# A change to a kernel

A Trainium2 kernel in Tile for eight cores. Each change is traced through the code before it is run; then its result is given, and at the end why.

## The inputs

From the reference program:

~~~python
D_MODEL = 1024
BATCH = 1
SEQ = 1024
DEPTH = 2
N_A_LAYERS = DEPTH // 2
N_B_LAYERS = DEPTH - N_A_LAYERS
MEM_TOKENS = 256
MEM_HEADS = 4
MEM_HEAD_DIM = 64
MEM_WIDTH = MEM_HEADS * MEM_HEAD_DIM
CONV_CH = D_MODEL - MEM_WIDTH
CONV_WIDTH = 31
MIX_WIDTH_A = CONV_CH + MEM_WIDTH
SB_HEADS = 4
SB_HEAD_DIM = 128
SB_WIDTH = SB_HEADS * SB_HEAD_DIM
MIX_WIDTH_B = SB_WIDTH + MEM_WIDTH
Q_BLOCK = 128
N_GROUPS = 4
EXPERTS_PER_GROUP = 4
EXPERT_TOP_K = 2
EXPERT_HIDDEN = D_MODEL // 8
EPS = 1e-6
kernel_name = "yoco_conformer_stickbreak_hmoe"
~~~

The reference program's inputs, by name, type and shape, before any split over the cores:

~~~text
x: bfloat16 [1, 1024, 1024]
mem: bfloat16 [1, 256, 1024]
mem_norm_g: bfloat16 [1024]
mix_norm_g: bfloat16 [2, 1024]
ffn_norm_g: bfloat16 [2, 1024]
w_in_a: bfloat16 [1, 1024, 1792]
conv_w: bfloat16 [1, 31, 768]
conv_ln_g: bfloat16 [1, 768]
conv_ln_b: bfloat16 [1, 768]
w_out_a: bfloat16 [1, 1024, 1024]
w_in_b: bfloat16 [1, 1024, 768]
sb_q_norm_g: bfloat16 [1, 128]
w_out_b: bfloat16 [1, 768, 1024]
kv_norm_g: bfloat16 [1024]
w_kv: bfloat16 [1024, 1024]
sb_k_norm_g: bfloat16 [128]
w_mem_kv: bfloat16 [2, 1024, 512]
mem_q_norm_g: bfloat16 [2, 64]
mem_k_norm_g: bfloat16 [2, 64]
router_g_w: bfloat16 [2, 1024, 4]
router_g_b: bfloat16 [2, 4]
router_e_w: bfloat16 [2, 4, 1024, 4]
router_e_b: bfloat16 [2, 4, 4]
moe_w_in: bfloat16 [2, 4, 4, 1024, 256]
moe_w_down: bfloat16 [2, 4, 4, 128, 1024]
~~~

## The kernel

This version passes the check below. Parts that the changes do not touch are left out, as marked.

~~~python
import numpy as np
import ml_dtypes
from concourse import mybir
import concourse.bass as bass
BF = mybir.dt.bfloat16
F32 = mybir.dt.float32
ACT = mybir.ActivationFunctionType
OP = mybir.AluOpType
AX = mybir.AxisListType
G8 = [list(range(8))]
ALL8 = ("core_a", "core_b", "hbm")
EPS = 1e-6
# ... lines 13 to 20 left out
def _consts():
# ... lines 22 to 37 left out
    c["ioc"] = np.broadcast_to(a(32) - 128.0, (128, 32))
    c["dm0"] = (t[:, None] < a(64)[None, :]).astype(float)
    c["dm1"] = (t[:, None] < 64 + a(64)[None, :]).astype(float)
    off, parts, o = {}, [], 0
    for k, v in c.items():
        off[k] = (o, v.shape[1])
        o += v.shape[1]
        parts.append(v)
    return np.concatenate(parts, 1).astype(ml_dtypes.bfloat16), off
def kernel(tc, ins, outs):
    nc = tc.nc
    V, S, T, P, SP = nc.vector, nc.scalar, nc.tensor, nc.gpsimd, nc.sync
    carr, coff = _consts()
# ... lines 51 to 59 stand in the diff
        SP.dma_start(out=xs[:], in_=ins["x"][0])
        cst = wp.tile([128, carr.shape[1]], BF, name="cst")
        SP.dma_start(out=cst[:], in_=cdram[:, :])
# ... lines 63 to 125 stand in the diff
            red = "reduce" in kw
            with tc.collective(replica_groups=G8, shared_outs=[out], shared_ins=[in_] if red else [], sems=1) as cc:
                inc = cc.remote_dma_broadcast_einops(out, in_, remote_sem=cc.sems[0], **kw)
                cc.wait_inc(cc.sems[0], inc, acquire=[out], acquire_for_writing=[in_] if red else [])
        def rsqrt(out, ss, n, width=1):
            t = small([128, width], name="rsq%d" % width)
            V.tensor_scalar(t[:], ss, 1.0 / n, EPS, OP.mult, OP.add)
            P.tensor_tensor(out, t[:], eps1[:, 0:width], OP.pow)
        def row_rstd(x_ap, n):
            junk = small([128, 1024], BF, name="junk", bufs=1)
            ss = small([128, 1], name="ss")
            S.activation(junk[:, 0:n], x_ap, ACT.Square, accum_out=ss[:])
            r_ = small([128, 1], name="rstd")
            rsqrt(r_[:], ss[:], n)
            return r_
        def transpose8(dst, src, gain=None, n=8, eng=None):
            b = bank(BF)
            for k in range(n):
                T.transpose(b[:, 128 * k:128 * k + 128], src[:, 128 * k:128 * k + 128], C("ident"))
            bv = b[:, 0:128 * n].rearrange("p (k t) -> p k t", k=n)
            if gain is None:
                h = n // 2
                V.tensor_copy(dst[:, 0:h], bv[:, 0:h])
# ... lines 149 to 164 stand in the diff
        V.tensor_copy(gT[:, 0:62], gb[:, 0:62])
        def gain(nm):
            o, n = grow[nm]
            return gT[:, o:o + n]
        def split_gain(hi, lo, w, nm):
            g_ = gain(nm)
            V.tensor_tensor(hi, w[:], g_.unsqueeze(2).to_broadcast([128, 8, hi.shape[2]]), OP.mult)
            for k in range(8):
                V.scalar_tensor_tensor(lo[:, k], w[:, k], g_[:, k:k + 1], hi[:, k], OP.mult, OP.subtract)
        wag = wa[:].rearrange("p k a n -> p k (a n)")
        V.tensor_tensor(wag, wa[:].rearrange("p k a n -> p k (a n)"), gain("mix0").unsqueeze(2).to_broadcast([128, 8, 192]), OP.mult)
        clh = wp.tile([128, 12], F32, name="clh")
        o_, _ = grow["clg"]
        V.tensor_scalar(clh[:], gT[:, o_:o_ + 12], 0.5, None, OP.mult)
        sbg = wp.tile([128, 1], F32, name="sbg")
        V.scalar_tensor_tensor(sbg[:], gain("sbq"), float(128 ** -0.5), gain("sbk"), OP.mult, OP.mult)
        mT = small([128, 2, 8, 128], BF, name="mT", bufs=1, tag="moexT")
# ... lines 182 to 189 left out
        for b in range(2):
            for k in range(8):
                for j in range(2):
                    T.matmul(mb[:, 128 * b:128 * b + 128], lhsT=mT[:, b, k, :], rhs=wmh[:, j, k],
# ... lines 194 to 196 left out
        for b in range(2):
            S.activation(mjk[:], mb[:, 128 * b:128 * b + 64], ACT.Square, scale=rm[:, b:b + 1], accum_out=mss[:, b:b + 1])
# ... lines 199 to 206 left out
        for b in range(2):
            V.scalar_tensor_tensor(mkf[:, b], mb[:, 128 * b:128 * b + 64], mrs[:, b:b + 1], mgp[:], OP.mult, OP.mult)
            split(mkf[:, b], mkv[:, b, 0], mkv[:, b, 1])
            V.tensor_scalar(mvf[:, b], mb[:, 128 * b + 64:128 * b + 128], rm[:, b:b + 1], None, OP.mult)
# ... lines 211 to 222 stand in the diff
            kz = wp.tile([128, 4, 2, 256], BF, name="kz%d" % l, tag="kz")
            vz = wp.tile([128, 4, 2, 2 - l, 128], BF, name="vz%d" % l, tag="vz")
            P.memset(kz[:], 0.0)
            P.memset(vz[:], 0.0)
            for pr in range(2):
                b_ = bank(BF)
                for j in range(2):
                    for b in range(2):
                        kin = small([128, 2, 64], BF, name="kin")
                        P.tensor_copy(kin[:], mall[:, 4 * l + 2 * pr:4 * l + 2 * pr + 2, b, j, :])
                        T.transpose(b_[:, 256 * j + 128 * b:256 * j + 128 * b + 128], kin[:].rearrange("p a n -> p (a n)"), C("ident"))
                for hh in range(2):
                    sl = slice(64 * hh, 64 * hh + 64)
                    V.tensor_copy(kz[sl, 2 * pr + hh], b_[sl, 0:512].rearrange("p (j m) -> p j m", j=2))
# ... lines 237 to 243 stand in the diff
            S.activation(sq[:], qb.rearrange("p (h d) -> p h d", h=4), ACT.Square, scale=rtok)
            ss = small([128, 4], name="mqss")
            V.tensor_reduce(ss[:], sq[:], AX.X, OP.add)
            rq = small([128, 4], name="mqr")
            rsqrt(rq[:], ss[:], 64, 4)
            V.tensor_scalar(rq[:], rq[:], rtok, None, OP.mult)
            tb = bank(BF)
            for j in range(2):
                for pr in range(2):
# ... lines 253 to 258 stand in the diff
                for n, (i, j) in enumerate(((0, 0), (0, 1), (1, 0))):
                    T.matmul(sb[h // 2][:, 256 * (h % 2):256 * (h % 2) + 256], lhsT=qT[:, i, h // 2, :], rhs=kz[:, h, j, :],
# ... lines 261 to 265 left out
            pe = small([128, 4, 256], BF, name="mpe", bufs=1)
            sm = small([128, 4], name="msum")
            for h in range(4):
                S.activation(pe[:, h], sb[h // 2][:, 256 * (h % 2):256 * (h % 2) + 256], ACT.Exp,
                             bias=nb[:, h:h + 1], scale=rq[:, h:h + 1], accum_out=sm[:, h:h + 1])
            rs = small([128, 4], name="mrec")
            V.reciprocal(rs[:], sm[:])
# ... lines 273 to 278 stand in the diff
            for pr in range(2):
                todo = [(2 * pr + hh, b, j) for hh in range(2) for b in range(2) for j in range(2 - l)]
                for i, (h, b, j) in enumerate(todo):
                    T.matmul(ob[:, 128 * pr:128 * pr + 128], lhsT=vz[:, h, b, j, :], rhs=pT[:, 2 * h + b, :],
                             start=(i == 0), stop=(i == len(todo) - 1))
            ov = ob[:, 0:256].rearrange("p (a t) -> p a t", a=2)
            if dlo is None:
# ... lines 286 to 301 stand in the diff
        for g in range(3):
            T.matmul(eb[:, 36 * g:36 * g + 36], lhsT=wbd[:, g].rearrange("p s c -> p (s c)"), rhs=C("E")[0:124, :], start=True, stop=True)
        V.tensor_copy(wr[:], eb[:, 0:108].rearrange("p (g j) -> p g j", g=3))
        for g in range(3):
            V.tensor_tensor(tw[:, g], C("cm").unsqueeze(1).to_broadcast([128, 36, 32]),
# ... lines 307 to 332 stand in the diff
        for i in range(2):
            cb = bank()
            for g in range(3):
                for m in range(9):
                    T.matmul(cb[:, 128 * g:128 * g + 128], lhsT=up[:, g, bass.ds(8 - m + i, 128, 2)],
                             rhs=tw[:, g, 4 * m:4 * m + 4, :].rearrange("p a c -> p (a c)"), start=(m == 0), stop=(m == 8))
            for g in range(3):
# ... lines 340 to 345 stand in the diff
            V.bn_stats(st[:, i], lf[:, 384 * i:384 * i + 384])
        mv = small([128, 2], name="bmv")
# ... lines 348 to 351 left out
        V.tensor_scalar(ln[:], lf, mv[:, 0:1], lr[:], OP.subtract, OP.mult)
        lb = bank(BF)
        for k in range(6):
# ... lines 355 to 366 stand in the diff
            for i in range(2):
                V.tensor_tensor(xout[:, 512 * i:512 * i + 512], bs[i][:], xin[:, 512 * i:512 * i + 512], OP.add)
        x1 = ap.tile([128, 1024], F32, name="x1", tag="x1")
        out_proj([(mixA[:, k, :], k if k < 8 else k - 2) for k in (6, 7, 8, 9, 0, 1, 2, 3, 4, 5)], woa, xs, x1)
        wi1 = wp.tile([128, 2, 8, 256], BF, name="wi1", tag="wqh")
        wd1 = wp.tile([128, 2, 1024], BF, name="wd1", tag="wq")
# ... lines 373 to 397 stand in the diff
            V.tensor_scalar(goh[:], lg[:, 0:4], gm[:], -1.0, OP.is_ge, OP.add)
            me = small([128, 4, 4], name="mel")
            V.scalar_tensor_tensor(me[:], goh[:].unsqueeze(2).to_broadcast([128, 4, 4]), 1e30,
                                   lg[:, 4:20].rearrange("p (g e) -> p g e", g=4), OP.mult, OP.add)
# ... lines 402 to 405 left out
            V.tensor_scalar(m2[:], mef, t8[:, 1:2], None, OP.is_ge)
            pb = bank()
# ... lines 408 to 429 stand in the diff
            eg = small([128, 4], name="eg")
            sg = small([128, 2], name="sg")
            S.activation(eg[:], lg[:, 0:4], ACT.Exp, bias=ngm[:, 0:1], accum_out=sg[:, 0:1])
            ee = small([128, 16], name="ee")
            S.activation(ee[:], mef, ACT.Exp, bias=ngm[:, 1:2])
            em = small([128, 16], name="em")
            V.tensor_tensor(em[:], ee[:], m2[:], OP.mult)
            V.tensor_reduce(sg[:, 1:2], em[:], AX.X, OP.add)
            sp_ = small([128, 1], name="sgp")
            V.scalar_tensor_tensor(sp_[:], sg[:, 0:1], 2.0, sg[:, 1:2], OP.mult, OP.mult)
            ri = small([128, 1], name="sgr")
# ... lines 441 to 492 stand in the diff
                k = 4 * hf + kk
                for j in range(2):
                    T.matmul(tb2[:, 128 * kk:128 * kk + 128], lhsT=x2s[:, j, 128 * k:128 * k + 128], rhs=C("ident"), start=(j == 0), stop=(j == 1))
            for kk in range(4):
                k = 4 * hf + kk
                tk = tb2[:, 128 * kk:128 * kk + 128]
                for dst, nm in ((sT, "kv"), (h2T, "mix1")):
                    S.activation(dst[:, 0, k], tk, ACT.Copy, scale=gain(nm)[:, k:k + 1])
# ... lines 501 to 512 stand in the diff
            S.activation(sq[:], b_[:].rearrange("p (h d) -> p h d", h=4), ACT.Square, scale=r2[:])
            ss = small([128, 4], name="hss")
            V.tensor_reduce(ss[:], sq[:], AX.X, OP.add)
            rq = small([128, 4], name="hrs")
            rsqrt(rq[:], ss[:], 128, 4)
            V.tensor_scalar(rq[:], rq[:], r2[:], None, OP.mult)
            o = small([128, 4, 128], BF, name=nm, bufs=1)
            V.tensor_tensor(o[:], b_[:].rearrange("p (h d) -> p h d", h=4), rq[:].unsqueeze(2).to_broadcast([128, 4, 128]), OP.mult)
            tb_ = bank(BF)
            for h in range(4):
                T.transpose(tb_[:, 128 * h:128 * h + 128], o[:, h], C("ident"))
            return tb_[:, 0:512].rearrange("p (h t) -> p h t", h=4)
        kt = head_norm(kb, "khat")
        for s in range(2):
            (S.copy if s else V.tensor_copy)(snd[:, :, s, 0:128], kt)
        qt = head_norm(qb, "qhat")
        for s in range(2):
            V.tensor_scalar(snd[:, :, s, 128:192], qt[:, :, 64 * s:64 * s + 64], sbg[:], None, OP.mult)
# ... lines 531 to 546 stand in the diff
            for b in mem:
                o = place[b][1]
                n = 64 * (8 - b)
                T.matmul(zb[:, o:o + n], lhsT=rca[:, b, 0:128], rhs=rca[:, b:8, 128:192], start=True, stop=True)
            S.activation(sp[:, bkx, 0:wid[bkx]], zb[:, 0:wid[bkx]], ACT.Softplus)
            S.activation(un[:, bkx, 0:wid[bkx]], zb[:, 0:wid[bkx]], ACT.Softplus, scale=-1.0)
# ... lines 553 to 559 stand in the diff
            for b in mem:
                o = place[b][1]
                n = 64 * (8 - b)
                T.matmul(rvb[:, o:o + n], lhsT=C("ident"), rhs=un[:, bkx, o:o + n], start=True, stop=False)
                for b2 in range(7, b, -1):
                    x_, y_ = place[b2]
                    n2 = 64 * (8 - b2)
                    T.matmul(rvb[:, o + n - n2:o + n], lhsT=C("ones"), rhs=sp[:, x_, y_:y_ + n2], start=False, stop=False)
                T.matmul(rvb[:, o:o + n], lhsT=C("us"), rhs=sp[:, bkx, o:o + n], start=False, stop=True)
            S.activation(wt[:, bkx, 0:wid[bkx]], rvb[:, 0:wid[bkx]], ACT.Exp, scale=-1.0)
            for b in mem:
                o = place[b][1]
                V.tensor_tensor(wt[:, bkx, o:o + 64], wt[:, bkx, o:o + 64], dmk[:], OP.mult)
        for b in range(8):
            x_, y_ = place[b]
            n = 64 * (8 - b)
            T.matmul(atb[:, 512 - n:512], lhsT=rca[:, b, 192:320], rhs=wt[:, x_, y_:y_ + n], start=(b == 0), stop=(b == 7), skip_group_check=True)
        ao = ap.tile([128, 8, 64], BF, name="ao")
        V.tensor_copy(ao[:], atb[:].rearrange("p (r t) -> p r t", r=8))
        art = ap.tile([128, 8, 64], BF, name="art")
        collective(art[:], ao[:], rearrange="R p S f -> S p R f")
        x3 = ap.tile([128, 1024], F32, name="x3", tag="x1")
        out_proj([(mixB[:, k, :], 4 + k) for k in range(2)] + [(art[:, 2 * k:2 * k + 2, :].rearrange("p a t -> p (a t)"), k) for k in range(4)], wob, x2, x3)
# ... lines 583 to 590 stand in the diff
~~~

## The check

Each version is built for the chip and then run in the instruction-level simulator with its race detector on. The run must end, and the outputs must be finite and agree with the reference within bounds. A version can fail by a data race, a semaphore race, a deadlock, NaN or inf, wrong values, a read of memory that it has not written, or a refusal by the build. The simulator fills memory that was never written with NaN and refuses most reads of bytes that still belong to an earlier tile. Tile gives a tile its slot at its first write; tiles of one tag take their slots in the order in which the code first writes them, while other ready work may be reordered; a deadlock over slots is found when the kernel is built.

## Change 1, to the kernel above

~~~diff
--- before.py
+++ after.py
@@ -51,9 +51,11 @@
     cdram = nc.inline_tensor(carr, name="kconsts")
     pid = nc.sync.partition_id()
     with tc.sbuf_pool(name="w", bufs=1) as wp, tc.sbuf_pool(name="a", bufs=1) as ap, \
-            tc.sbuf_pool(name="tmp", bufs=2) as tp, tc.psum_pool(name="ps", bufs=8) as pp:
+            tc.sbuf_pool(name="tmp", bufs=2) as tp, tc.psum_pool(name="ps", bufs=4) as pp:
         def bank(dt=F32, shape=None):
             return pp.tile([128, 512] if dt == F32 else [128, 1024], dt, name="bk", tag="bk")
+        def acc():
+            return pp.tile([128, 512], F32, name="acc", tag="acc")
         def small(shape, dt=F32, name="sm", bufs=2, tag=None):
             return tp.tile(shape, dt, name=name, tag=tag or name, bufs=bufs)
         xs = ap.tile([128, 1024], BF, name="xs")
@@ -63,63 +65,57 @@
         def C(k):
             o, n = coff[k]
             return cst[:, o:o + n]
-        gr = wp.tile([64, 128], BF, name="gr")
-        grow = {}
-        r = 0
-        for nm, src, n in (
-            ("mix0", ins["mix_norm_g"][0], 8), ("mix1", ins["mix_norm_g"][1], 8),
-            ("ffn0", ins["ffn_norm_g"][0], 8), ("ffn1", ins["ffn_norm_g"][1], 8),
-            ("kv", ins["kv_norm_g"], 8), ("memn", ins["mem_norm_g"], 8),
-            ("clg", ins["conv_ln_g"][0], 6), ("clb", ins["conv_ln_b"][0], 6),
-            ("sbq", ins["sb_q_norm_g"][0], 1), ("sbk", ins["sb_k_norm_g"], 1),
-        ):
-            S.dma_start(out=gr[r:r + n, :], in_=src.rearrange("(k p) -> k p", p=128))
-            grow[nm] = (r, n)
-            r += n
-        rb = wp.tile([128, 2, 20], BF, name="rb")
-        for l in range(2):
-            S.dma_start(out=rb[:, l, 0:4], in_=ins["router_g_b"][l:l + 1, :].to_broadcast([128, 4]))
-            S.dma_start(out=rb[:, l, 4:20], in_=ins["router_e_b"][l:l + 1].rearrange("o g e -> o (g e)").to_broadcast([128, 16]))
+        memt = ap.tile([128, 2, 1024], BF, name="memt", tag="t4a")
+        SP.dma_start(out=memt[:], in_=ins["mem"][0].rearrange("(b p) d -> p b d", p=128))
         wbd = wp.tile([124, 3, 4, 32], BF, name="wbd")
         P.memset(wbd[:], 0.0)
-        for s in range(4):
-            S.dma_start(out=wbd[31 * s:31 * s + 31, :, s, :], in_=ins["conv_w"][0].rearrange("j (g c) -> j g c", g=3))
+        gr = wp.tile([64, 128], BF, name="gr")
+        grow = {"mix0": (0, 8), "mix1": (8, 8), "ffn0": (16, 8), "ffn1": (24, 8), "kv": (32, 8), "memn": (40, 8),
+                "clg": (48, 6), "clb": (54, 6), "sbq": (60, 1), "sbk": (61, 1)}
+        for r0, src in ((0, ins["mix_norm_g"].rearrange("l (k p) -> (l k) p", p=128)), (40, ins["mem_norm_g"].rearrange("(k p) -> k p", p=128)),
+                        (16, ins["ffn_norm_g"].rearrange("l (k p) -> (l k) p", p=128)), (32, ins["kv_norm_g"].rearrange("(k p) -> k p", p=128)),
+                        (48, ins["conv_ln_g"][0].rearrange("(k p) -> k p", p=128)), (54, ins["conv_ln_b"][0].rearrange("(k p) -> k p", p=128)),
+                        (60, ins["sb_q_norm_g"][0:1, :]), (61, ins["sb_k_norm_g"].rearrange("(k p) -> k p", p=128))):
+            SP.dma_start(out=gr[r0:r0 + src.shape[0], :], in_=src)
         wa = wp.tile([128, 8, 2, 96], BF, name="wa")
         win = ins["w_in_a"][0].rearrange("(k p) n -> p k n", p=128)
         SP.dma_start(out=wa[:, :, 0, :], in_=win[:, :, bass.ds(pid * 96, 96)])
         SP.dma_start(out=wa[:, :, 1, :], in_=win[:, :, bass.ds(pid * 96 + 768, 96)])
-        memt = ap.tile([128, 2, 1024], BF, name="memt", tag="t4a")
-        SP.dma_start(out=memt[:], in_=ins["mem"][0].rearrange("(b p) d -> p b d", p=128))
         wmk = wp.tile([128, 8, 2, 64], BF, name="wmk")
         lsel, hsel = pid // 4, pid % 4
+        wmkv = ins["w_mem_kv"].rearrange("l (k p) n -> p (l k) n", p=128)
+        for kv in range(2):
+            SP.dma_start(out=wmk[:, :, kv, :], in_=wmkv[:, bass.ds(lsel * 8, 8), bass.ds(hsel * 64 + 256 * kv, 64)])
         mg = wp.tile([128, 2, 64], BF, name="mg")
         for i, nm in enumerate(("mem_q_norm_g", "mem_k_norm_g")):
             SP.dma_start(out=mg[:, i, :], in_=ins[nm][bass.ds(lsel, 1), :].to_broadcast([128, 64]))
-        wmkv = ins["w_mem_kv"].rearrange("l (k p) n -> p (l k) n", p=128)
-        for kv in range(2):
-            SP.dma_start(out=wmk[:, :, kv, :], in_=wmkv[:, bass.ds(lsel * 8, 8), bass.ds(hsel * 64 + 256 * kv, 64)])
-        rw = wp.tile([128, 2, 8, 20], BF, name="rw")
-        for l in range(2):
-            SP.dma_start(out=rw[:, l, :, 0:4], in_=ins["router_g_w"][l].rearrange("(k p) n -> p k n", p=128))
-            for g in range(4):
-                SP.dma_start(out=rw[:, l, :, 4 + 4 * g:8 + 4 * g], in_=ins["router_e_w"][l, g].rearrange("(k p) n -> p k n", p=128))
+        for s in range(4):
+            P.dma_start(out=wbd[31 * s:31 * s + 31, :, s, :], in_=ins["conv_w"][0].rearrange("j (g c) -> j g c", g=3))
         wq0 = wp.tile([128, 8, 256], BF, name="wq0", tag="wq")
         SP.dma_start(out=wq0[:], in_=win[:, :, 1536:1792])
+        rb = wp.tile([128, 2, 20], BF, name="rb")
+        rw = wp.tile([128, 2, 8, 20], BF, name="rw")
+        gfr = [wp.tile([128, 1024], BF, name="gfr0", tag="gfr")]
         woa = wp.tile([128, 8, 1024], BF, name="woa", tag="wo")
-        SP.dma_start(out=woa[:], in_=ins["w_out_a"][0].rearrange("(k p) n -> p k n", p=128))
-        wi, wd = [], []
         wi0 = wp.tile([128, 2, 8, 256], BF, name="wi0")
         wd0 = wp.tile([128, 2, 1024], BF, name="wd0")
+        wkv = wp.tile([128, 8, 1024], BF, name="wkv")
+        wib = wp.tile([128, 8, 768], BF, name="wib")
         wi, wd = [wi0], [wd0]
-        def load_moe(l):
-            for e in range(2):
-                SP.dma_start(out=wi[l][:, e], in_=ins["moe_w_in"][l, 0, e].rearrange("(k p) n -> p k n", p=128))
-            SP.dma_start(out=wd[l][:], in_=ins["moe_w_down"][l, 0].rearrange("e p n -> p e n"))
-        load_moe(0)
-        wkv = wp.tile([128, 8, 1024], BF, name="wkv")
-        SP.dma_start(out=wkv[:], in_=ins["w_kv"].rearrange("(k p) n -> p k n", p=128))
-        wib = wp.tile([128, 8, 768], BF, name="wib")
-        SP.dma_start(out=wib[:], in_=ins["w_in_b"][0].rearrange("(k p) n -> p k n", p=128))
+        def gated(src, *parts):
+            for dst, in_ in parts:
+                c_ = dst
+                while len(c_.shape) > 2:
+                    c_ = c_[:, 0]
+                P.tensor_copy(c_[0:1, 0:1], src)
+            for dst, in_ in parts:
+                SP.dma_start(out=dst, in_=in_)
+        def moe_parts(l):
+            return [(wi[l][:, e], ins["moe_w_in"][l, 0, e].rearrange("(k p) n -> p k n", p=128)) for e in range(2)] + \
+                [(wd[l][:], ins["moe_w_down"][l, 0].rearrange("e p n -> p e n"))]
+        def row_parts(w, src, step):
+            v = src.rearrange("(k p) n -> p k n", p=128)
+            return [(w[:, k:k + step], v[:, k:k + step]) for k in range(0, v.shape[1], step)]
         eps1 = wp.tile([128, 8], F32, name="mhalf")
         P.memset(eps1[:], -0.5)
         def collective(out, in_, **kw):
@@ -149,16 +145,27 @@
                 S.copy(dst[:, h:n], bv[:, h:n])
             else:
                 V.tensor_tensor(dst[:], bv, gain.unsqueeze(2).to_broadcast([128, n, 128]), OP.mult)
+        identf = wp.tile([128, 128], F32, name="identf")
+        V.tensor_copy(identf[:], C("ident"))
         def split(src, hi, lo, eng=V):
             S.copy(hi, src)
             eng.tensor_tensor(lo, src, hi, OP.subtract)
-        hT = ap.tile([128, 8, 128], BF, name="hT0", tag="hT")
-        transpose8(hT, xs)
-        hall = ap.tile([128, 8, 8, 128], BF, name="hall", tag="big16")
-        collective(hall[:], hT[:], repeat="R p k t -> S p R k t")
+        hTx = ap.tile([128, 1026], BF, name="hT0")
+        hT = hTx[:, 0:1024].rearrange("p (k t) -> p k t", k=8)
+        hb_ = bank(BF)
+        for k in range(8):
+            T.transpose(hb_[:, 128 * k:128 * k + 128], xs[:, 128 * k:128 * k + 128], C("ident"))
+        V.tensor_copy(hTx[:, 0:512], hb_[:, 0:512])
+        V.tensor_copy(hTx[:, 512:1024], hb_[:, 512:1024])
         rx = row_rstd(xs[:], 1024)
-        rall = ap.tile([128, 8, 1], F32, name="rall")
-        collective(rall[:], rx[:], repeat="R p f -> S p R f")
+        V.tensor_copy(hTx[:, 1024:1025], rx[:])
+        V.tensor_tensor(hTx[:, 1025:1026], rx[:], hTx[:, 1024:1025], OP.subtract)
+        hall = ap.tile([128, 8, 1026], BF, name="hall", tag="big16")
+        hl2 = [hall[:, :, 0:512], hall[:, :, 512:1026]]
+        with tc.collective(replica_groups=G8, shared_outs=hl2, sems=2) as cc:
+            incs = [cc.remote_dma_broadcast_einops(hl2[i], hTx[:, 512 * i:512 + 514 * i], remote_sem=cc.sems[i], repeat="R p f -> S p R f") for i in range(2)]
+            for i in range(2):
+                cc.wait_inc(cc.sems[i], incs[i], acquire=[hl2[i]])
         gT = wp.tile([128, 64], F32, name="gT")
         gb = bank(BF)
         T.transpose(gb[:, 0:62], gr[0:62, :], C("ident")[0:62, 0:62])
@@ -211,12 +218,19 @@
             split(mvf[:, b], mkv[:, b, 2], mkv[:, b, 3])
         mall = ap.tile([128, 8, 2, 4, 64], BF, name="mall", tag="mall")
         collective(mall[:].rearrange("p r b f n -> p r (b f n)"), mkv[:].rearrange("p b f n -> p (b f n)"), repeat="R p f -> S p R f")
-        rwh = wp.tile([128, 2, 8, 2, 20], BF, name="rwh")
+        gated(hall[0:1, 0, 1024:1025], *row_parts(woa, ins["w_out_a"][0], 4))
+        SP.dma_start(out=rb[:, :, 0:4], in_=ins["router_g_b"][:, :].unsqueeze(0).to_broadcast([128, 2, 4]))
         for l in range(2):
-            rf = small([128, 8, 20], name="rf")
-            P.tensor_tensor(rf[:], rw[:, l], gain("ffn%d" % l).unsqueeze(2).to_broadcast([128, 8, 20]), OP.mult)
-            P.tensor_copy(rwh[:, l, :, 0, :], rf[:])
-            P.tensor_tensor(rwh[:, l, :, 1, :], rf[:], rwh[:, l, :, 0, :], OP.subtract)
+            SP.dma_start(out=rb[:, l, 4:20], in_=ins["router_e_b"][l:l + 1].rearrange("o g e -> o (g e)").to_broadcast([128, 16]))
+            if l == 0:
+                SP.dma_start(out=gfr[0][:], in_=ins["ffn_norm_g"][0:1, :].to_broadcast([128, 1024]))
+            SP.dma_start(out=rw[:, l, :, 0:4], in_=ins["router_g_w"][l].rearrange("(k p) n -> p k n", p=128))
+            for g in range(4):
+                SP.dma_start(out=rw[:, l, :, 4 + 4 * g:8 + 4 * g], in_=ins["router_e_w"][l, g].rearrange("(k p) n -> p k n", p=128))
+        gated(mall[0:1, 0, 0, 0, 0:1], *moe_parts(0))
+        rwf = wp.tile([128, 2, 8, 20], F32, name="rwf")
+        for l in range(2):
+            P.tensor_tensor(rwf[:, l], rw[:, l], gain("ffn%d" % l).unsqueeze(2).to_broadcast([128, 8, 20]), OP.mult)
         memk = [None, None]
         memv = [None, None]
         def prep_mem(l):
@@ -237,7 +251,6 @@
                     P.tensor_copy(vz[:, 2 * pr + hh, :, :, 64 * hh:64 * hh + 64], mall[:, 4 * l + 2 * pr + hh, :, 2:4 - l, :])
             memk[l], memv[l] = kz, vz
         def mem_attn(l, qb, rtok, dst, dlo=None):
-            kz, vz = memk[l], memv[l]
             qs = small([128, 2, 256], BF, name="mqs", bufs=1)
             split(qb, qs[:, 0], qs[:, 1])
             sq = small([128, 4, 64], name="msq", bufs=1)
@@ -253,6 +266,8 @@
                     T.transpose(tb[:, 256 * j + 128 * pr:256 * j + 128 * pr + 128], qs[:, j, 128 * pr:128 * pr + 128], C("ident"))
             qT = small([128, 2, 2, 128], BF, name="mqT", bufs=1)
             V.tensor_copy(qT[:], tb[:, 0:512].rearrange("p (j a t) -> p j a t", j=2, a=2))
+            yield
+            kz, vz = memk[l], memv[l]
             sb = [bank(), bank()]
             mx = small([128, 4], name="mmx")
             for h in range(4):
@@ -273,6 +288,7 @@
             pn = small([128, 4, 256], BF, name="mpn", bufs=1)
             for h in range(4):
                 V.tensor_scalar(pn[:, h], pe[:, h], rs[:, h:h + 1], None, OP.mult)
+            yield
             pT = small([128, 8, 128], BF, name="mpT", bufs=1)
             transpose8(pT, pn[:].rearrange("p h m -> p (h m)"))
             ob = bank()
@@ -286,16 +302,16 @@
                 V.tensor_copy(dst, ov)
             else:
                 split(ov, dst, dlo)
+            yield
         wqh = wp.tile([128, 2, 8, 256], BF, name="wqh", tag="wqh")
         split_gain(wqh[:, 0], wqh[:, 1], wq0, "mix0")
         qab = bank()
         for k in range(8):
             for j in range(2):
                 T.matmul(qab[:, 0:256], lhsT=hT[:, k, :], rhs=wqh[:, j, k, :], start=(k == 0 and j == 0), stop=(k == 7 and j == 1))
-        prep_mem(0)
         mixA = ap.tile([128, 10, 128], BF, name="mixA")
-        mem_attn(0, qab[:, 0:256], rx[:], mixA[:, 6:8, :], mixA[:, 8:10, :])
-        prep_mem(1)
+        mem0 = mem_attn(0, qab[:, 0:256], rx[:], mixA[:, 6:8, :], mixA[:, 8:10, :])
+        next(mem0)
         tw = wp.tile([128, 3, 36, 32], BF, name="tw", tag="w8")
         eb = bank()
         wr = small([128, 3, 36], BF, name="wr")
@@ -307,26 +323,35 @@
                             wr[:, g].unsqueeze(2).to_broadcast([128, 36, 32]), OP.mult)
         up = ap.tile([128, 3, 264], BF, name="up")
         P.memset(up[:, :, 0:8], 0.0)
+        rall = small([128, 8], name="rall")
+        V.tensor_tensor(rall[:].unsqueeze(2), hall[:, :, 1024:1025], hall[:, :, 1025:1026], OP.add)
+        rh = small([128, 8], name="rhalf")
+        V.tensor_scalar(rh[:], rall[:], 0.5, None, OP.mult)
+        pmr = small([128, 8, 4], name="pmr", bufs=1)
+        V.tensor_tensor(pmr[:], C("pm").unsqueeze(1).to_broadcast([128, 8, 4]), rall[:].unsqueeze(2).to_broadcast([128, 8, 4]), OP.mult)
+        pbs = [acc() for _ in range(4)]
         ub = [bank(), bank()]
-        rh = small([128, 8], name="rhalf")
-        V.tensor_scalar(rh[:], rall[:].rearrange("p r o -> p (r o)"), 0.5, None, OP.mult)
-        pmr = small([128, 8, 4], name="pmr", bufs=1)
-        V.tensor_tensor(pmr[:], C("pm").unsqueeze(1).to_broadcast([128, 8, 4]), rall[:].to_broadcast([128, 8, 4]), OP.mult)
+        def uproj(s, half):
+            for k in range(4 * half, 4 * half + 4):
+                T.matmul(pbs[s // 2][:, 192 * (s % 2):192 * (s % 2) + 192], lhsT=hall[:, s, 128 * k:128 * k + 128], rhs=wag[:, k, :],
+                         start=(k == 0 and s % 2 == 0), stop=(k == 7), skip_group_check=True)
         for s in range(8):
-            pb = bank()
-            for k in range(8):
-                T.matmul(pb[:, 0:192], lhsT=hall[:, s, k, :], rhs=wag[:, k, :], start=(k == 0), stop=(k == 7))
+            uproj(s, 0)
+        prep_mem(0)
+        for s in range(8):
+            uproj(s, 1)
+            pb = pbs[s // 2][:, 192 * (s % 2):192 * (s % 2) + 192]
             th = small([128, 96], BF, name="glut")
             S.activation(th[:], pb[:, 96:192], ACT.Tanh, scale=rh[:, s:s + 1])
             cg = small([128, 3, 1, 32], BF, name="gluc")
             V.scalar_tensor_tensor(cg[:].rearrange("p g o c -> p (g o c)"), th[:], 1.0, pb[:, 0:96], OP.add, OP.mult)
             cmk = small([128, 3, 4, 32], BF, name="glum", bufs=2)
-            for g in range(3):
-                V.tensor_tensor(cmk[:, g], cg[:, g].to_broadcast([128, 4, 32]),
-                                pmr[:, s].unsqueeze(2).to_broadcast([128, 4, 32]), OP.mult)
+            V.tensor_tensor(cmk[:], cg[:].to_broadcast([128, 3, 4, 32]),
+                            pmr[:, s:s + 1].unsqueeze(3).to_broadcast([128, 3, 4, 32]), OP.mult)
             for g in range(3):
                 dst = ub[0][:, 256 * g + 32 * s:256 * g + 32 * s + 32] if g < 2 else ub[1][:, 32 * s:32 * s + 32]
                 T.matmul(dst, lhsT=cmk[:, g].rearrange("p s c -> p (s c)"), rhs=C("sel"), start=True, stop=True)
+        next(mem0)
         S.copy(up[:, 0:2, 8:264], ub[0][:].rearrange("p (g t) -> p g t", g=2))
         V.tensor_copy(up[:, 2, 8:264], ub[1][:, 0:256])
         cv = ap.tile([128, 2, 4, 96], BF, name="cv")
@@ -340,6 +365,9 @@
                 (S.copy if g % 2 else V.tensor_copy)(cv[:, i, :, 32 * g:32 * g + 32], cb[:, 128 * g:128 * g + 128].rearrange("p (a c) -> p a c", a=4))
         lnx = ap.tile([128, 8, 96], BF, name="lnx")
         collective(lnx[:], cv[:].rearrange("q i p c -> q (i p) c"), rearrange="R (S t) a c -> S (t a) R c")
+        next(mem0)
+        prep_mem(1)
+        gated(lnx[0:1, 0, 0:1], *row_parts(wkv, ins["w_kv"], 4))
         lf = lnx[:].rearrange("p r c -> p (r c)")
         st = small([128, 2, 6], name="bst")
         for i in range(2):
@@ -355,12 +383,17 @@
             T.transpose(lb[:, 128 * k:128 * k + 128], ln[:, 128 * k:128 * k + 128], C("ident"))
         lth = small([128, 6, 128], BF, name="lth", bufs=1)
         ly = small([128, 6, 128], BF, name="ly", bufs=1)
-        for k in range(6):
-            S.activation(lth[:, k], lb[:, 128 * k:128 * k + 128], ACT.Tanh, scale=clh[:, k:k + 1], bias=clh[:, 6 + k:7 + k])
-            V.tensor_scalar(ly[:, k], lb[:, 128 * k:128 * k + 128], clh[:, k:k + 1], clh[:, 6 + k:7 + k], OP.mult, OP.add)
-        V.scalar_tensor_tensor(mixA[:, 0:6, :], lth[:], 1.0, ly[:], OP.add, OP.mult)
+        for h in range(2):
+            sl = slice(3 * h, 3 * h + 3)
+            V.tensor_tensor(ly[:, sl], lb[:, 384 * h:384 * h + 384].rearrange("p (k t) -> p k t", k=3),
+                            clh[:, 3 * h:3 * h + 3].unsqueeze(2).to_broadcast([128, 3, 128]), OP.mult)
+            V.tensor_tensor(ly[:, sl], ly[:, sl], clh[:, 6 + 3 * h:9 + 3 * h].unsqueeze(2).to_broadcast([128, 3, 128]), OP.add)
+            S.activation(lth[:, sl], ly[:, sl], ACT.Tanh)
+        for h in range(2):
+            sl = slice(3 * h, 3 * h + 3)
+            V.scalar_tensor_tensor(mixA[:, sl, :], lth[:, sl], 1.0, ly[:, sl], OP.add, OP.mult)
         def out_proj(order, w, xin, xout):
-            bs = [bank(), bank()]
+            bs = [acc(), acc()]
             for n, (lhs, k) in enumerate(order):
                 for i in range(2):
                     T.matmul(bs[i][:], lhsT=lhs, rhs=w[:, k, 512 * i:512 * i + 512], start=(n == 0), stop=(n == len(order) - 1))
@@ -373,25 +406,31 @@
         wi.append(wi1)
         wd.append(wd1)
         wob = wp.tile([128, 6, 1024], BF, name="wob", tag="wo")
-        SP.dma_start(out=wob[:], in_=ins["w_out_b"][0].rearrange("(k p) n -> p k n", p=128))
-        load_moe(1)
         def moe(l, xin, emit):
-            rr = row_rstd(xin[:], 1024)
+            xTf = small([128, 8, 128], F32, name="moexT", bufs=1)
+            ss = small([128, 2], name="moess")
+            for hf in range(2):
+                junk = small([128, 1024], BF, name="junk", bufs=1)
+                S.activation(junk[:, 0:512], xin[:, 512 * hf:512 * hf + 512], ACT.Square, accum_out=ss[:, hf:hf + 1])
+                b = bank()
+                for k in range(4):
+                    T.transpose(b[:, 128 * k:128 * k + 128], xin[:, 512 * hf + 128 * k:512 * hf + 128 * k + 128], identf[:])
+                V.tensor_copy(xTf[:, 4 * hf:4 * hf + 4], b[:].rearrange("p (k t) -> p k t", k=4))
+            st_ = small([128, 1], name="moest")
+            V.tensor_scalar(st_[:], ss[:, 0:1], ss[:, 1:2], 1.0 / 1024, OP.add, OP.mult)
+            V.tensor_scalar(st_[:], st_[:], EPS, None, OP.add)
+            rr = small([128, 1], name="moerr")
+            P.tensor_tensor(rr[:], st_[:], eps1[:, 0:1], OP.pow)
             xn = small([128, 1024], BF, name="moexn", bufs=1)
-            V.tensor_scalar(xn[:], xin[:], rr[:], None, OP.mult)
-            xl = small([128, 1024], BF, name="moexl", bufs=1)
-            V.scalar_tensor_tensor(xl[:], xin[:], rr[:], xn[:], OP.mult, OP.subtract)
-            xT = small([128, 2, 8, 128], BF, name="moexT", bufs=1)
-            transpose8(xT[:, 0], xn)
-            transpose8(xT[:, 1], xl)
             lgb = bank()
-            for j in range(2):
-                for k in range(8):
-                    T.matmul(lgb[:, 0:40], lhsT=xT[:, j, k, :], rhs=rwh[:, l, k].rearrange("p a n -> p (a n)"),
-                             start=(k == 0 and j == 0), stop=(k == 7 and j == 1))
+            for k in range(8):
+                T.matmul(lgb[:, 0:20], lhsT=xTf[:, k, :], rhs=rwf[:, l, k], start=(k == 0), stop=(k == 7))
             lg = small([128, 20], name="lg")
-            V.tensor_tensor(lg[:], lgb[:, 0:20], rb[:, l], OP.add)
-            V.tensor_tensor(lg[:], lg[:], lgb[:, 20:40], OP.add)
+            V.scalar_tensor_tensor(lg[:], lgb[:, 0:20], rr[:], rb[:, l], OP.mult, OP.add)
+            for hf in range(2):
+                xr = small([128, 512], F32, name="moexr", bufs=1)
+                S.activation(xr[:], xin[:, 512 * hf:512 * hf + 512], ACT.Copy, scale=rr[:])
+                P.tensor_tensor(xn[:, 512 * hf:512 * hf + 512], xr[:], gfr[l][:, 512 * hf:512 * hf + 512], OP.mult)
             gm = small([128, 1], name="gmx")
             V.tensor_reduce(gm[:], lg[:, 0:4], AX.X, OP.max)
             goh = small([128, 4], name="goh")
@@ -408,22 +447,29 @@
             T.matmul(pb[:, 0:16], lhsT=C("tl"), rhs=m2[:], start=True, stop=True)
             pos = small([128, 16], BF, name="pos")
             V.scalar_tensor_tensor(pos[:], m2[:], -128.0, pb[:, 0:16], OP.mult, OP.add)
-            sh = small([128, 16, 32], BF, name="shot", bufs=1)
-            V.tensor_tensor(sh[:], C("ioc").unsqueeze(1).to_broadcast([128, 16, 32]),
-                            pos[:].unsqueeze(2).to_broadcast([128, 16, 32]), OP.is_equal)
-            shf = sh[:].rearrange("p e c -> p (e c)")
-            dsp = ap.tile([128, 8, 8, 64], BF, name="dsp", tag="m8a")
-            gn = gain("ffn%d" % l)
-            for k in range(8):
-                db = bank()
-                T.matmul(db[:], lhsT=xn[:, 128 * k:128 * k + 128], rhs=shf, start=True, stop=True)
-                dv = db[:].rearrange("p (r s) -> p r s", r=8)
-                if k % 2:
-                    S.activation(dsp[:, :, k, :], dv, ACT.Copy, scale=gn[:, k:k + 1])
-                else:
-                    V.tensor_scalar(dsp[:, :, k, :], dv, gn[:, k:k + 1], None, OP.mult)
-            rcv = ap.tile([128, 8, 8, 64], BF, name="rcv", tag="m8b")
-            collective(rcv[:].rearrange("p r k s -> p r (k s)"), dsp[:].rearrange("p r k s -> p r (k s)"), rearrange="R p S f -> S p R f")
+            sh = small([128, 2, 8, 32], BF, name="shot", bufs=1)
+            pv = pos[:].rearrange("p (r e) -> p e r", e=2)
+            for e in range(2):
+                V.tensor_tensor(sh[:, e], C("ioc").unsqueeze(1).to_broadcast([128, 8, 32]),
+                                pv[:, e].unsqueeze(2).to_broadcast([128, 8, 32]), OP.is_equal)
+            dsp = [ap.tile([128, 8, 8, 32], BF, name="dsp%d" % e, tag="da%d" % e) for e in range(2)]
+            rcv = [ap.tile([128, 8, 8, 32], BF, name="rcv%d" % e, tag="rc%d" % e) for e in range(2)]
+            rcf = [t[:].rearrange("p r k s -> p r (k s)") for t in rcv]
+            with tc.collective(replica_groups=G8, shared_outs=rcf, sems=2) as cc:
+                incs = []
+                for e in range(2):
+                    for kk in range(4):
+                        db = bank()
+                        for j in range(2):
+                            k = 2 * kk + j
+                            T.matmul(db[:, 256 * j:256 * j + 256], lhsT=xn[:, 128 * k:128 * k + 128], rhs=sh[:, e].rearrange("p r c -> p (r c)"), start=True, stop=True)
+                        dv = db[:].rearrange("p (j r s) -> p r j s", j=2, r=8)
+                        (S.copy if kk % 2 else V.tensor_copy)(dsp[e][:, :, 2 * kk:2 * kk + 2, :], dv)
+                    incs.append(cc.remote_dma_broadcast_einops(rcf[e], dsp[e][:].rearrange("p r k s -> p r (k s)"), remote_sem=cc.sems[e], rearrange="R p S f -> S p R f"))
+                for e in range(2):
+                    cc.wait_inc(cc.sems[e], incs[e], acquire=[rcf[e]])
+            if l == 0:
+                gated(rcv[1][0:1, 0, 0, 0:1], *row_parts(wib, ins["w_in_b"][0], 4))
             ngm = small([128, 2], name="ngm")
             V.tensor_scalar(ngm[:, 0:1], gm[:], -1.0, None, OP.mult)
             V.tensor_scalar(ngm[:, 1:2], t8[:, 0:1], -1.0, None, OP.mult)
@@ -441,52 +487,63 @@
             V.reciprocal(ri[:], sp_[:])
             gt = small([128, 16], BF, name="gates")
             V.tensor_scalar(gt[:], em[:], ri[:], None, OP.mult)
-            wc = small([128, 16, 32], BF, name="wcm", bufs=1)
-            V.tensor_tensor(wc[:], sh[:], gt[:].unsqueeze(2).to_broadcast([128, 16, 32]), OP.mult)
-            wc2 = small([128, 2, 2, 8, 16], BF, name="wcp", bufs=1)
+            wc = small([128, 2, 2, 8, 16], BF, name="wcm", bufs=1)
+            gv = gt[:].rearrange("p (r e) -> p e r", e=2)
             for e in range(2):
                 for i in range(2):
-                    P.tensor_copy(wc2[:, e, i], wc[:].rearrange("p (r e) c -> p r e c", e=2)[:, :, e, 16 * i:16 * i + 16])
+                    V.tensor_tensor(wc[:, e, i], sh[:, e, :, 16 * i:16 * i + 16], gv[:, e].unsqueeze(2).to_broadcast([128, 8, 16]), OP.mult)
             wcT = small([128, 4, 128], BF, name="wcT", bufs=1)
-            transpose8(wcT, wc2[:].rearrange("p e i r c -> p (e i r c)"), n=4)
-            ysb = ap.tile([128, 4, 1024], BF, name="ysb", tag="m8a")
+            transpose8(wcT, wc[:].rearrange("p e i r c -> p (e i r c)"), n=4)
+            ysb = [ap.tile([128, 2, 1024], BF, name="ysb%d" % e, tag="da%d" % e) for e in range(2)]
+            yrc = ap.tile([128, 2, 2, 1024], BF, name="yrc", tag="mall" if l else "big16")
+            if l == 0:
+                yv.append(yrc)
+            with tc.collective(replica_groups=G8, shared_outs=[yrc[:, 0], yrc[:, 1]], sems=2) as cc:
+                incs = []
+                for e in range(2):
+                    hb = [bank(), bank()]
+                    for half in range(2):
+                        for k in range(8):
+                            T.matmul(hb[half][:, 0:256], lhsT=wi[l][:, e, k, 128 * half:128 * half + 128],
+                                     rhs=rcv[e][:, :, k, :], start=(k == 0), stop=(k == 7))
+                    tha = small([128, 256], BF, name="moeth")
+                    S.activation(tha[:], hb[0][:, 0:256], ACT.Tanh, scale=0.5)
+                    t1 = small([128, 256], BF, name="moet1")
+                    V.scalar_tensor_tensor(t1[:], tha[:], 1.0, hb[0][:, 0:256], OP.add, OP.mult)
+                    act = small([128, 2, 8, 16], BF, name="moeact")
+                    for i in range(2):
+                        V.tensor_tensor(act[:, i], t1[:].rearrange("p (r i c) -> p r i c", r=8, i=2)[:, :, i],
+                                        hb[1][:, 0:256].rearrange("p (r i c) -> p r i c", r=8, i=2)[:, :, i], OP.mult)
+                    for i in range(2):
+                        for hf in range(2):
+                            yb = bank()
+                            T.matmul(yb[:], lhsT=act[:, i].rearrange("p r c -> p (r c)"), rhs=wd[l][:, e, 512 * hf:512 * hf + 512], start=True, stop=True)
+                            (V.tensor_copy if hf else S.copy)(ysb[e][:, i, 512 * hf:512 * hf + 512], yb[:])
+                    incs.append(cc.remote_dma_broadcast_einops(yrc[:, e], ysb[e][:], remote_sem=cc.sems[e], rearrange="R (S c) k d -> S (R c) k d"))
+                for e in range(2):
+                    cc.wait_inc(cc.sems[e], incs[e], acquire=[yrc[:, e]])
+            ob = [acc(), acc()]
             for e in range(2):
-                hb = bank()
-                for half in range(2):
-                    for k in range(8):
-                        T.matmul(hb[:, 256 * half:256 * half + 256], lhsT=wi[l][:, e, k, 128 * half:128 * half + 128],
-                                 rhs=rcv[:, :, k, 32 * e:32 * e + 32], start=(k == 0), stop=(k == 7))
-                tha = small([128, 256], BF, name="moeth")
-                S.activation(tha[:], hb[:, 0:256], ACT.Tanh, scale=0.5)
-                t1 = small([128, 256], BF, name="moet1")
-                V.scalar_tensor_tensor(t1[:], tha[:], 1.0, hb[:, 0:256], OP.add, OP.mult)
-                act = small([128, 2, 8, 16], BF, name="moeact")
-                for i in range(2):
-                    V.tensor_tensor(act[:, i], t1[:].rearrange("p (r i c) -> p r i c", r=8, i=2)[:, :, i],
-                                    hb[:, 256:512].rearrange("p (r i c) -> p r i c", r=8, i=2)[:, :, i], OP.mult)
-                for i in range(2):
-                    for hf in range(2):
-                        yb = bank()
-                        T.matmul(yb[:], lhsT=act[:, i].rearrange("p r c -> p (r c)"), rhs=wd[l][:, e, 512 * hf:512 * hf + 512], start=True, stop=True)
-                        (V.tensor_copy if hf else S.copy)(ysb[:, 2 * e + i, 512 * hf:512 * hf + 512], yb[:])
-            yrc = ap.tile([128, 4, 1024], BF, name="yrc", tag="m8b")
-            collective(yrc[:], ysb[:], rearrange="R (S c) k d -> S (R c) k d")
+                for hf in range(2):
+                    for i in range(2):
+                        T.matmul(ob[hf][:], lhsT=wcT[:, 2 * e + i, :], rhs=yrc[:, e, i, 512 * hf:512 * hf + 512], start=(e + i == 0), stop=(e + i == 2))
+            emit(ob)
+        x2 = ap.tile([128, 1024], F32, name="x2", tag="t4a")
+        yv = []
+        def emit0(ob):
             for hf in range(2):
-                ob = bank()
-                for j in range(4):
-                    T.matmul(ob[:], lhsT=wcT[:, j, :], rhs=yrc[:, j, 512 * hf:512 * hf + 512], start=(j == 0), stop=(j == 3))
-                emit(hf, ob)
-        x2 = ap.tile([128, 1024], F32, name="x2", tag="t4a")
-        def emit0(hf, ob):
-            V.tensor_tensor(x2[:, 512 * hf:512 * hf + 512], ob[:], x1[:, 512 * hf:512 * hf + 512], OP.add)
+                V.tensor_tensor(x2[:, 512 * hf:512 * hf + 512], ob[hf][:], x1[:, 512 * hf:512 * hf + 512], OP.add)
         moe(0, x1, emit0)
+        gfr.append(wp.tile([128, 1024], BF, name="gfr1", tag="gfr"))
+        SP.dma_start(out=gfr[1][:], in_=ins["ffn_norm_g"][1:2, :].to_broadcast([128, 1024]))
+        gated(yv[0][0:1, 1, 0, 0:1], *(moe_parts(1) + row_parts(wob, ins["w_out_b"][0], 3)))
         r2 = row_rstd(x2[:], 1024)
         lb16 = ap.tile([128, 3, 2, 1024], BF, name="lb16", tag="big16")
         x2s = lb16[:, 0]
         split(x2[:], x2s[:, 0], x2s[:, 1])
         sT = lb16[:, 1].rearrange("p j (k t) -> p j k t", k=8)
         h2T = lb16[:, 2].rearrange("p j (k t) -> p j k t", k=8)
-        kb, qb, vb, mqb = bank(), bank(), bank(), bank()
+        kb, qb, vb, mqb = acc(), acc(), acc(), acc()
         for hf in range(2):
             tb2 = bank()
             for kk in range(4):
@@ -501,12 +558,19 @@
                     V.scalar_tensor_tensor(dst[:, 1, k], tk, gain(nm)[:, k:k + 1], dst[:, 0, k], OP.mult, OP.subtract)
         for k in range(8):
             for j in range(2):
-                st_, sp_ = (k == 0 and j == 0), (k == 7 and j == 1)
-                T.matmul(kb[:], lhsT=sT[:, j, k, :], rhs=wkv[:, k, 0:512], start=st_, stop=sp_)
-                if j == 0:
-                    T.matmul(vb[:], lhsT=sT[:, j, k, :], rhs=wkv[:, k, 512:1024], start=(k == 0), stop=(k == 7))
-                T.matmul(qb[:], lhsT=h2T[:, j, k, :], rhs=wib[:, k, 0:512], start=st_, stop=sp_)
-                T.matmul(mqb[:, 0:256], lhsT=h2T[:, j, k, :], rhs=wib[:, k, 512:768], start=st_, stop=sp_)
+                T.matmul(mqb[:, 0:256], lhsT=h2T[:, j, k, :], rhs=wib[:, k, 512:768], start=(k == 0 and j == 0), stop=(k == 7 and j == 1))
+        mixB = ap.tile([128, 2, 128], BF, name="mixB")
+        mem1 = mem_attn(1, mqb[:, 0:256], r2[:], mixB[:])
+        next(mem1)
+        for k in range(8):
+            for j in range(2):
+                T.matmul(kb[:], lhsT=sT[:, j, k, :], rhs=wkv[:, k, 0:512], start=(k == 0 and j == 0), stop=(k == 7 and j == 1))
+        next(mem1)
+        for k in range(8):
+            for j in range(2):
+                T.matmul(qb[:], lhsT=h2T[:, j, k, :], rhs=wib[:, k, 0:512], start=(k == 0 and j == 0), stop=(k == 7 and j == 1))
+        for k in range(8):
+            T.matmul(vb[:], lhsT=sT[:, 0, k, :], rhs=wkv[:, k, 512:1024], start=(k == 0), stop=(k == 7))
         snd = ap.tile([128, 4, 2, 320], BF, name="snd", tag="t5")
         def head_norm(b_, nm):
             sq = small([128, 4, 128], name="hsq", bufs=1)
@@ -531,16 +595,17 @@
             S.activation(snd[:, :, s, 192:320], vb[:].rearrange("p (h d) -> p h d", h=4), ACT.Copy, scale=r2[:])
         rca = ap.tile([128, 8, 320], BF, name="rca", tag="mall")
         collective(rca[:], snd[:].rearrange("p h s f -> p (h s) f"), rearrange="R p S f -> S p R f")
-        mixB = ap.tile([128, 2, 128], BF, name="mixB")
-        mem_attn(1, mqb[:, 0:256], r2[:], mixB[:])
+        next(mem1)
+        wsm = small([128, 1], name="wsm")
+        S.activation(wsm[:], gT[:, 0:1], ACT.Softplus)
         dmk = wp.tile([128, 64], BF, name="dmk")
         o0, _ = coff["dm0"]
         SP.dma_start(out=dmk[:], in_=cdram[:, bass.ds((pid % 2) * 64 + o0, 64)])
         place = {0: (0, 0), 1: (1, 0), 2: (2, 0), 3: (3, 0), 5: (3, 320), 4: (4, 0), 6: (4, 256), 7: (4, 384)}
         wid = {0: 512, 1: 448, 2: 384, 3: 512, 4: 448}
         sp = ap.tile([128, 5, 512], BF, name="spl", tag="t5")
-        un = ap.tile([128, 5, 512], BF, name="unl", tag="m8a")
-        wt = ap.tile([128, 5, 512], BF, name="wts", tag="m8b")
+        uw = ap.tile([128, 2, 5, 512], BF, name="unwt", tag="big16")
+        un, wt = uw[:, 0], uw[:, 1]
         for bkx in (4, 3, 2, 1, 0):
             zb = bank()
             mem = [b for b in range(8) if place[b][0] == bkx]
@@ -553,7 +618,7 @@
             for b in mem:
                 o = place[b][1]
                 V.tensor_tensor(sp[:, bkx, o:o + 64], sp[:, bkx, o:o + 64], dmk[:], OP.mult)
-        atb = bank()
+        atb = acc()
         for n_, bkx in enumerate((4, 3, 2, 1, 0)):
             rvb = bank()
             mem = [b for b in range(8) if place[b][0] == bkx]
@@ -583,8 +648,14 @@
         xo = ap.tile([128, 2, 512], BF, name="xo")
         xfb = ap.tile([128, 2, 8, 512], BF, name="xfb", tag="big16")
         o3 = outs[0][0].rearrange("(r p) d -> p r d", p=128)
-        def emit1(hf, ob):
-            V.tensor_tensor(xo[:, hf], ob[:], x3[:, 512 * hf:512 * hf + 512], OP.add)
-            collective(xfb[:, hf], xo[:, hf], repeat="R p f -> S p R f")
-            SP.dma_start(out=o3[:, :, 512 * hf:512 * hf + 512], in_=xfb[:, hf])
+        def emit1(ob):
+            with tc.collective(replica_groups=G8, shared_outs=[xfb[:, 0], xfb[:, 1]], sems=2) as cc:
+                incs = []
+                for hf in range(2):
+                    V.tensor_tensor(xo[:, hf], ob[hf][:], x3[:, 512 * hf:512 * hf + 512], OP.add)
+                    incs.append(cc.remote_dma_broadcast_einops(xfb[:, hf], xo[:, hf], remote_sem=cc.sems[hf], repeat="R p f -> S p R f"))
+                for hf in range(2):
+                    cc.wait_inc(cc.sems[hf], incs[hf], acquire=[xfb[:, hf]])
+            for hf in range(2):
+                SP.dma_start(out=o3[:, :, 512 * hf:512 * hf + 512], in_=xfb[:, hf])
         moe(1, x3, emit1)
~~~

### Trace

1. Hunks in order.
- Pools: `ps` goes to bufs=4 with tags "bk" and "acc".
- Loads: reordered; `gr` is filled by eight DMAs; `gated` and `row_parts` are new.
- First broadcast: `hTx` and `hall` are 1026 wide, with two sems.
- Router: `rwf` and `identf` are F32.
- `mem_attn` becomes a generator, `prep_mem` moves, and `uproj` splits into halves on four acc banks.
- LN activation is regrouped.
- `moe`: F32 router, `gfr`, per-expert `dsp`/`rcv`/`ysb`, `yrc` on big16 or mall.
- Layer B: projections are split around `mem1`; `uw` goes on big16.
- `emit1`: two sends in one block.

2. PSUM capacity. Two tags of 4 slots at 2 KiB make 8 banks. Acc users in turn: `pbs` 4, `bs` 2, `ob` 2, then mqb, kb, qb, vb 4, `atb` 1, `bs` 2, `ob` 2. The four `pbs` end in the GLU reads before `out_proj` needs any. First writes after layer A come in code order mqb, kb, qb, vb, and each later slot awaits only earlier readers. mqb is read by the first section of `mem1`; kb, qb and vb by `head_norm` and the `snd` copies; `atb` follows.

3. Does "bk" stall? Worst stretch: `ub` holds two slots while the second `next(mem0)` takes `sb`, two more. The total is 4, and that section asks for no other in its printed lines (261 to 265 are left out). `S.copy(up...)` then frees `ub`, and `cb` follows. `prep_mem(0)` takes its `b_` before `ub` is first written, although `ub`'s tile() call stands earlier; the slot comes at the first write. In `moe`, `hb` takes two and `yb` uses the rest, each freed by its copy.

4. `uproj` accumulation. s=0,k=0 has start=True and clears the bits of the bank. s=0,k=1..3 add in columns 0:192. s=1,k=0 has start=False; columns 192:384 have clear bits, so it overwrites, which is the Trainium skill's PSUM idiom of `first_mm` only on the first matmul of a bank with disjoint columns. s=2 starts the next bank; s=7,k=0 is a non-start in bank 3. In the second half k=4..7 there is no start anywhere, so nothing is cleared. Could s=1,k=0 overtake s=0,k=0? Both write the same bank of one tile, where Tile gives two TensorE instructions queue order, so s=0 comes first. While ACT and DVE read s=0's columns, PE writes s=1's in the same bank; Tile serializes pairs of two engines in one bank.

5. The broadcast. Slices for i=0 are `hTx[:, 0:512]`, for i=1 `512:1026`; destinations `hall[:, :, 0:512]` and `512:1026`. Column 1024 is bf16(rx), 1025 the remainder, both written before the second send. Each part has its own sem and wait. `rall` sums the two columns; `uproj(s,1)` reads up to column 1024. All read bytes are written.

6. `gr` rows. mix_norm_g gives 2*8=16 rows at 0, ffn 16 at 16, kv 32, memn 40, clg 48, clb 54, sbq 60, sbk 61. The dictionary `grow` agrees, and rows 0:62 are complete for the transpose.

7. `gated`. For `wi[l][:, e]`, shape [128,8,256], the loop strips to [128,256], then P writes one element and SP overwrites it: a tracked write after write. Sources are [1,1] slices: `hall[0:1,0,1024:1025]`, `mall[0:1,0,0,0,0:1]`, `yv[0][0:1,1,0,0:1]`. All lie in SBUF, legal for GpSimd. Could gating close a cycle? woa waits for hall, wi0 for mall, wkv for lnx, wib for rcv of layer 0, and wi1, wd1, wob for yrc of layer 0. Each source is produced without the weight it gates. wob reuses "wo" after woa's `out_proj`, wi1 reuses wqh after qab, wd1 reuses wq0 after `split_gain`, gfr1 comes after `moe(0)` has read gfr0.

8. Generator order. The first `next(mem0)` ends before `kz, vz = memk[l]`. `prep_mem(0)` runs between the uproj halves, so `memk[0]` exists at the second. kz0 is last read in section two and vz0 in section three; `prep_mem(1)` follows the third `next(mem0)`, so its memset into the single "kz" and "vz" slots waits only on earlier instructions. `mem1` takes `memk[1]` at its second `next`, and its third writes `mixB` before the last `out_proj`. Each generator is advanced three times and has three yields.

9. GLU operands. `cg[:]` [128,3,1,32] broadcasts to [128,3,4,32]; `pmr[:, s:s+1].unsqueeze(3)` is [128,1,4,1] and broadcasts alike. The value equals the former per-group product. In LN, `ly` = lb*clh + clh shift, and tanh of `ly` is the former tanh with scale and bias, up to one more bf16 rounding.

10. Router. F32 transposes go into an F32 bank with an F32 identity. xTf is 8*128*4=4096 bytes, the same as `mT` under tag moexT. `lgb` = x·(w·g), then times `rr` plus `rb`: the norm commutes with the product. `ss[:,0]+ss[:,1]` over 1024, plus EPS, pow -0.5 is correct. `xn` takes `xr`*`gfr`, so the gain dropped from the `dsp` copies has moved there; `gfr` for the right layer is loaded before.

11. Dispatch by hand. `pos` column 2r+e becomes `pv[:, e, r]`; `sh` is [e,r,c]. Two matmuls fill db columns 0:256 and 256:512, k=2kk and 2kk+1; `(j r s) -> r j s` matches `dsp[e][:, :, 2kk:2kk+2, :]`. Each group is one matmul, so the second start clears only bits that nobody needs. On return `act[:, i]` has columns (r c); the send splits partitions (S c), and the receiver gets (R c). `wc` is ordered e,i,r,c, so `wcT` chunk 2e+i has partitions (r c), matching `yrc[:, e, i]`. The `ob` group: e+i=0 starts, (0,1) and (1,0) add, e+i=2 stops. The order is right for each hf.

12. Slots reused around the sends. dsp and ysb share "da%d": 8*8*32*2=4096 and 2*1024*2=4096. Could ysb0 overwrite dsp0 while a peer's copy is outgoing? The release of a tile depends on all its accessors, the send included, so the first ysb0 write waits; ysb1 likewise. yrc of layer 0 follows hall on big16; hall's readers, the gate read and `uproj`, all precede. lb16, uw, xfb follow in code order, and the yv gate read precedes lb16's first write. "mall": mall, rca, yrc of layer 1, with rca read out at `atb`.

13. Legality and space. DVE reads at most one PSUM operand in `act`, `cg`, `lg`. GpSimd touches only SBUF in `xn`, `rr`, `rwf`. The moe buffers stay at 16384 bytes; `gfr`, `identf`, `moexr` add about 4.6 KB while `moexl`, `wcp`, `rf` and part of `wcm` drop as much. Growth is small; the total cannot be formed.

14. `emit1` and `wsm`. Each half of xfb has its own sem, and stores follow the block. `wsm` takes softplus of a written gT column and feeds nothing.

15. Weighing. No step yields a certain or likely fault. The riskiest new access is the non-start first write of the odd `uproj` slots, closed by `start=(k == 0 and s % 2 == 0)` clearing the whole bank before them. Next is reuse of `da%d` behind a send, closed by the tile's release. How the collective block treats compute placed inside it is not printed and leaves some doubt. The forecast is a pass.

Verdict before the run: it passes the check (chance of passing: 77 in 100).

### Result

The version passed the check.

## Why change 1 passed

A near version produced NaN or inf:

~~~text
concourse.bass_interp.WorkerFailure: Worker process crashed during simulation: 6 (exit code 1), 7 (exit code 1)
Worker 6 raised bass_rust.NonfiniteError: hT0_152 has 1 nan elements, 0.0015199416342412452%
(The other workers' errors are in this exception's `raised`, and on stderr.)
~~~

From that version to this one:

~~~diff
--- before.py
+++ after.py
@@ -159,5 +159,6 @@
         V.tensor_copy(hTx[:, 512:1024], hb_[:, 512:1024])
         rx = row_rstd(xs[:], 1024)
-        P.tensor_copy(hTx[:, 1024:1026].bitcast(F32), rx[:])
+        V.tensor_copy(hTx[:, 1024:1025], rx[:])
+        V.tensor_tensor(hTx[:, 1025:1026], rx[:], hTx[:, 1024:1025], OP.subtract)
         hall = ap.tile([128, 8, 1026], BF, name="hall", tag="big16")
         hl2 = [hall[:, :, 0:512], hall[:, :, 512:1026]]
@@ -324,5 +325,5 @@
         P.memset(up[:, :, 0:8], 0.0)
         rall = small([128, 8], name="rall")
-        V.tensor_copy(rall[:].unsqueeze(2), hall[:, :, 1024:1026].bitcast(F32))
+        V.tensor_tensor(rall[:].unsqueeze(2), hall[:, :, 1024:1025], hall[:, :, 1025:1026], OP.add)
         rh = small([128, 8], name="rhalf")
         V.tensor_scalar(rh[:], rall[:], 0.5, None, OP.mult)
@@ -334,5 +335,5 @@
             for k in range(4 * half, 4 * half + 4):
                 T.matmul(pbs[s // 2][:, 192 * (s % 2):192 * (s % 2) + 192], lhsT=hall[:, s, 128 * k:128 * k + 128], rhs=wag[:, k, :],
-                         start=(k == 0), stop=(k == 7), skip_group_check=True)
+                         start=(k == 0 and s % 2 == 0), stop=(k == 7), skip_group_check=True)
         for s in range(8):
             uproj(s, 0)
~~~

The version holds because `hTx` carries the statistic as two true bf16 values: `V.tensor_copy(hTx[:, 1024:1025], rx[:])` and the remainder in column 1025, added again into `rall`. The near version stored the four bytes of an fp32 through `hTx[:, 1024:1026].bitcast(F32)`. One bf16 element is then the low half of an fp32, whose bits can form a NaN. The message fits: 128*514 = 65792 elements go in the second send, and 1/65792 is 0.00152%, one NaN element in `hT0`. Whether a partition's low half is a NaN pattern depends on the data; workers 6 and 7 crashed, and the error printed is worker 6's.

The rule, from the message and the code: the simulator judged the sent slice as bf16, although the receiver would have read it back as fp32.

The other easy break is the flag. With `start=(k == 0)`, the start for odd `s` clears the bank's bits, as the skill's PSUM page states. The even slice's k=4 would then overwrite its k=0..3 sum. `start=(k == 0 and s % 2 == 0)` prevents this. The near run died earlier, so this effect was not run.

On a chip. No chip run of this version is shown, and a pass in the simulator leaves that open.

The trace in hindsight. The forecast was right. Step 4 closed the flag risk. Step 5 stated the bf16 pair but never asked about NaN patterns in raw bytes, which is where the near version failed. False: step 9, "up to one more bf16 rounding": `ly` is now rounded after the product and after the sum, and the tanh, which formerly took `lb` directly, reads that, so its argument has two more. Step 13, "part of `wcm` drop": old 16*32*2 and new 2*2*8*16*2 are both 1024 bytes; the drops are `moexl` 2048, `wcp` 1024 and `rf` 2*640, in all 4352 against 4608 added. Step 3 rested on lines 261 to 265, left out, and its `S.copy(up...)` frees only `ub[0]`; the `V.tensor_copy` after it frees `ub[1]`. These lists are short, without harm: step 7's gate sources omit those in `lnx` and `rcv[1]`, and step 12's readers of `hall` omit `rall`, which also precedes. Step 15's doubt about compute inside a collective block is settled by the run, for the simulator only.

To carry over. When a change packs an fp32 into a bf16 tile that is sent, check whether each half read as bf16 can be NaN. When accumulation groups in one PSUM bank and quadrant are interleaved, check that no matmul there after the first has start.
